# A change to a kernel

A Trainium2 kernel in raw Bass. Each change is traced through the code before it is run; then its result is given, and at the end why.

## The inputs

From the reference program:

~~~python
D_MODEL = 1024
BATCH = 1
SEQ = 512
DEPTH = 1
DEC_BATCH = 1
DEC_SEQ = 256
PAST_LEN = 128
A_GROUPS = 8
A_WIDTH = 512
A_CHUNK = 128
A_GROUP_DIM = A_WIDTH // A_GROUPS
HG_HEADS = 8
HG_DK = 128
HG_DV = 128
HG_WIDTH = HG_HEADS * HG_DK
HG_CHUNK = 32
N_IN = 2 * A_WIDTH + 5 * HG_WIDTH + 2 * D_MODEL
N_EXPERTS = 64
TOP_K = 6
N_GROUPS = 8
TOPK_GROUPS = 4
EXPERT_DIM = 256
SHARED_DIM = 256
ROUTED_SCALE = 2.5
MOE_BLOCK = 128
ALPHA = (2.0 * DEPTH) ** 0.25
BETA = (8.0 * DEPTH) ** -0.25
LN_EPS = 1e-5
RMS_EPS = 1e-6
kernel_name = "hybrid_gmlp_hgrn2_moe_encoder"
_drawn_inputs = setup_inputs
def setup_inputs(seed: int = 0) -> dict:
    key = jax.random.key(seed)
    ks = iter(jax.random.split(key, 40))
    nrm = lambda shape, s: jax.random.normal(next(ks), shape, jnp.float32) * s
    gain = lambda shape: 1.0 + nrm(shape, 0.02)
    L, D, E = DEPTH, D_MODEL, N_EXPERTS
    return {
        "x_prompt": nrm((BATCH, SEQ, D), 1.0),
        "x_sample": nrm((DEC_BATCH, DEC_SEQ, D), 1.0),
        "ln_in_g": gain((D,)),
        "ln_in_b": nrm((D,), 0.02),
        "w_in": nrm((L, D, N_IN), D ** -0.5),
        "a_ln_g": gain((L, A_WIDTH)),
        "a_ln_b": nrm((L, A_WIDTH), 0.02),
        "a_ws": nrm((L, A_GROUPS, A_CHUNK, A_CHUNK), A_CHUNK ** -0.5),
        "a_sb": gain((L, A_CHUNK, A_GROUPS)),
        "hg_lb_logits": nrm((2, L + 1, HG_WIDTH), 0.5),
        "hg_norm_g": gain((L, HG_WIDTH)),
        "w_pa": nrm((L, A_WIDTH, D), A_WIDTH ** -0.5 * BETA),
        "w_pb": nrm((L, HG_WIDTH, D), HG_WIDTH ** -0.5 * BETA),
        "w_o": nrm((L, D, D), D ** -0.5 * BETA),
        "ln1_g": gain((L, D)),
        "ln1_b": nrm((L, D), 0.02),
        "w_router": nrm((L, D, E), D ** -0.5),
        "router_bias": nrm((L, E), 0.01),
        "w_e_gate": nrm((L, E, D, EXPERT_DIM), D ** -0.5),
        "w_e_up": nrm((L, E, D, EXPERT_DIM), D ** -0.5),
        "w_e_down": nrm((L, E, EXPERT_DIM, D), EXPERT_DIM ** -0.5 * BETA),
        "w_sh_gate": nrm((L, D, SHARED_DIM), D ** -0.5),
        "w_sh_up": nrm((L, D, SHARED_DIM), D ** -0.5),
        "w_sh_down": nrm((L, SHARED_DIM, D), SHARED_DIM ** -0.5 * BETA),
        "ln2_g": gain((L, D)),
        "ln2_b": nrm((L, D), 0.02),
    }
def setup_inputs(seed=0):
    import zlib
    import numpy as np
    out = dict(_drawn_inputs(seed))
    spreads = {}
    factors = {'a_ln_g': 3.808,
     'a_ln_b': 4.451,
     'a_sb': 3.509,
     'hg_lb_logits': 2.811,
     'hg_norm_g': 4.383,
     'ln2_g': 2.851,
     'ln2_b': 2.806}
    for name, (base, spread) in spreads.items():
        noise = np.random.default_rng([zlib.crc32(name.encode()), seed]).standard_normal(out[name].shape)
        drawn = base * np.exp(spread * noise) if base else spread * noise
        out[name] = __import__('jax').numpy.asarray(drawn.astype(out[name].dtype))
    for name, factor in factors.items():
        out[name] = (out[name] * factor).astype(out[name].dtype)
    return out
~~~

## The kernel

This version passes the check below. Parts that the changes do not touch are left out, as marked.

~~~python
from contextlib import ExitStack
import numpy as np
import concourse.bass as bass
import concourse.mybir as mybir
F32 = mybir.dt.float32
I32 = mybir.dt.int32
U32 = mybir.dt.uint32
ALU = mybir.AluOpType
ACT = mybir.ActivationFunctionType
AX = mybir.AxisListType
P = 128
D = 1024
SEQ, DEC_SEQ = 512, 256
T = SEQ + DEC_SEQ
NT = T // P
NTP = SEQ // P
KC = D // P
# ... lines 18 to 21 left out
H = 8
DK = 128
LEVELS = 7
E = 64
EG = 8
TOPK = 6
TOPG = 4
F = 256
# ... lines 30 to 34 left out
def ranks_in_turn():
    large, middle, small = list(range(10, 0, -1)), list(range(11, 43)), list(range(63, 42, -1))
    first, small = small[:4], small[4:]
# ... lines 38 to 42 left out
NR = -(-STARTS[E] // UNITS)
ODD = NR % 2
# ... lines 45 to 52 left out
NREST = most_rest_blocks()
NCOL = NR + NREST + 1
STORES = 16 * ((NR - ODD) // 2)
GATHERS = STORES + 16
NB = 6
EW = 6 * D
SCALE = 2.5
ALPHA = 2.0 ** 0.25
# ... lines 61 to 65 left out
K_IDENT = 0
K_ONES = K_IDENT + P
K_TRI = K_ONES + P
K_IOTA = K_TRI + P
K_MASK = K_IOTA + P
K_IOTAP = K_MASK + LEVELS * P
K_RANK = K_IOTAP + 1
K_START = K_RANK + 1
K_ROOM = K_START + 1
K_DST = K_ROOM + 1
NCONST = K_DST + NT * TOPK
# ... lines 77 to 119 left out
        self.eng, self.sem, self.n = eng, sem, 0
    def link(self, ins):
        self.n += 1
        ins.then_inc(self.sem, 1)
        self.eng.wait_ge(self.sem, self.n)
# ... lines 125 to 128 left out
def build(nc, d):
    with ExitStack() as ctx:
# ... lines 131 to 134 left out
        def sem(name):
            return ctx.enter_context(nc.semaphore(name))
        con = sb("con", NCONST)
        rA = sb("rA", KC * T)
        rB = sb("rB", KC * T)
        rCD = sb("rCD", 2 * KC * T)
        rEF = sb("rEF", 2 * KC * T)
        aTr = sb("aTr", 4 * T)
        hw = sb("hw", 3 * KC * P)
        ew = sb("ew", 6 * D)
        rows = sb("rows", 2 * D)
# ... lines 146 to 150 left out
        lbw = sb("lbw", 4 * 4 * H)
# ... lines 152 to 157 left out
        bexp = sb("bexp", 2)
        nbi = sb("nbi", 8, I32)
        ident = con[:, K_IDENT:K_IDENT + P]
        ones = con[:, K_ONES:K_ONES + P]
        tri = con[:, K_TRI:K_TRI + P]
        iota = con[:, K_IOTA:K_IOTA + P]
        def slabs(ap, c):
            return ap.rearrange("p (c n) -> p c n", c=c)
# ... lines 166 to 172 left out
        x2 = slabs(rB[:, :], NT)
# ... lines 174 to 179 left out
        wsh = slabs(rCD[:, KC * D:KC * D + KC * 2 * F], KC)
# ... lines 181 to 186 left out
        acc = x1_back
        x2T = slabs(rEF[:, KC * T:], KC)
        aT = slabs(aTr[:, :], 4)
        wsh_d = slabs(aTr[:, 0:2 * D], 2)
# ... lines 191 to 201 left out
        def scratch(n, name="ew"):
            region = {"ew": ew, "hw": hw}[name]
            cut[name] += n
            assert cut[name] <= {"ew": 6 * D, "hw": 3 * D}[name]
            return region[:, cut[name] - n:cut[name]]
        NK = NT * TOPK
        wr_sb = slabs(hw[:, 2 * D:2 * D + KC * E], KC)
        lgT = hw[:, 2 * D + KC * E:2 * D + KC * E + P]
        onehot, work = scratch(NK * E), scratch(NK * E)
        score, select, posd = (scratch(NT * E) for _ in range(3))
        biased, allowed = scratch(E), scratch(E)
        def chosen_before(i):
            return select[:, 0:E] if i == 1 else posd[:, (i - 1) * E:i * E]
        best, second, gsum, gcnt, gmask = (scratch(EG) for _ in range(5))
# ... lines 216 to 240 stand in the diff
        xT = [slabs(aTr[:, n * D:(n + 1) * D], KC) for n in range(2)]
        yrow = [aTr[:, 2 * D:3 * D], hw[:, 2 * D:3 * D]]
# ... lines 243 to 248 stand in the diff
        tblti = rows[:, 6 * F + 3 * P:6 * F + 4 * P].bitcast(I32)
        tokcol, dstcol, gcol = nbi[:, 4:5], nbi[:, 5:6], nbi[:, 6:7].bitcast(F32)
        pg = ps("pg", 1024)
        pA = ps("pA", 1024)
        pB = ps("pB", 1024)
# ... lines 254 to 259 stand in the diff
            return pX[0:E, 0:P] if i < NT - 2 else pA[0:E, (i - NT + 2) * P:(i - NT + 3) * P]
        def turned_logits_at(i):
            return pX[:, 512:512 + E] if i < NT - 2 else pA[:, 512 + (i - NT + 2) * E:512 + (i - NT + 3) * E]
        def big_bank(fill):
            return (pg, pX)[(fill // 2) % 2 if fill < 4 else 0][:, (fill % 2) * 512:(fill % 2) * 512 + 512]
# ... lines 265 to 271 left out
        dve = sem("dve_chain")
# ... lines 273 to 308 left out
        pb_filled = sem("r_projected")
# ... lines 310 to 314 left out
        z_taken = sem("out_projection_taken")
        x2_ready = sem("x2_ready")
        x2_stored = sem("x2_stored")
        x2t_filled = sem("x2T_in_psum")
        x2t_evicted = sem("x2T_in_sbuf")
        s_wr = sem("router_loaded")
        s_wsh = sem("shared_expert_loaded")
        lg_filled = sem("logits_in_psum")
        lg_evicted = sem("logits_in_sbuf")
# ... lines 324 to 328 left out
        oh_ready = sem("slot_onehots_ready")
        ohp_ready = sem("place_onehots_ready")
        low_ready = sem("slots_ready")
        oh_used = sem("slot_onehots_used")
# ... lines 333 to 336 left out
        blk_ready = sem("turn_column_ready")
        blk_filled = sem("turn_row_in_psum")
        blki_ready = sem("turns_ready")
        rest_ready = sem("rest_column_ready")
        rest_filled = sem("rest_row_in_psum")
        resti_ready = sem("rest_experts_ready")
        tb_ready = sem("tables_ready")
        sh_gu = sem("shared_gate_up_in_psum")
        sh_silu = sem("shared_silu_ready")
        sh_h = sem("shared_hidden_ready")
        sh_ht = sem("shared_hiddenT_in_psum")
# ... lines 348 to 353 stand in the diff
        silu_ready = sem("silu_ready")
        h_ready = sem("hidden_ready")
        ht_filled = sem("hiddenT_in_psum")
        ht_ready = sem("hiddenT_ready")
        y_filled = sem("down_in_psum")
# ... lines 359 to 365 stand in the diff
        y_stored = [sem(f"y_scattered{n}") for n in range(2)]
        s_yb = [[sem(f"routed_rows_loaded{n}_{m}") for m in range(2)] for n in range(NB - 1)]
        half_added = sem("last_two_rows_added")
# ... lines 369 to 375 left out
        def _(sp):
            w_in = d["w_in"].rearrange("(p c) n -> p c n", c=KC)
            sp.dma_start(x_in[:, 0, :], d["x_prompt"][0:P, :]).then_inc(s_x[0], 16)
            sp.dma_start(con[:, :], d["consts"]).then_inc(s_con, 16)
            sp.dma_start(rows[:, 0:D], d["ln_in_g"].to_broadcast([P, D])).then_inc(s_rows, 16)
            sp.dma_start(rows[:, D:], d["ln_in_b"].to_broadcast([P, D])).then_inc(s_rows, 16)
# ... lines 382 to 401 left out
            sp.dma_start(rows[:, 0:AW], d["a_ln_g"].to_broadcast([P, AW])).then_inc(s_aln, 16)
            sp.dma_start(rows[:, AW:2 * AW], d["a_ln_b"].to_broadcast([P, AW])).then_inc(s_aln, 16)
# ... lines 404 to 424 left out
            with sp.Fori(1, KC) as f:
                sp.wait_ge(pa_filled, f)
                sp.dma_start(hw3[0][:, 0:4, :], w_pa[:, :, bass.ds(f * P, P)]).then_inc(s_pa, 16)
                sp.wait_ge(pb_filled, f)
# ... lines 429 to 431 left out
            sp.dma_start(wsh[:, :, 0:F], d["w_sh_gate"].rearrange("(p c) n -> p c n", c=KC)).then_inc(s_wsh, 16)
            sp.dma_start(wsh[:, :, F:], d["w_sh_up"].rearrange("(p c) n -> p c n", c=KC)).then_inc(s_wsh, 16)
            sp.dma_start(rows[:, 0:D], d["ln1_g"].to_broadcast([P, D])).then_inc(s_ln1, 16)
            sp.dma_start(rows[:, D:], d["ln1_b"].to_broadcast([P, D])).then_inc(s_ln1, 16)
# ... lines 436 to 438 left out
            sp.dma_start(wsh_d, d["w_sh_down"].rearrange("(j p) n -> p j n", p=P)).then_inc(s_wsh, 16)
# ... lines 440 to 443 left out
            for i in range(NT):
                sp.wait_ge(x2_ready, i + 1)
                sp.dma_start(d["x2_dram"][i * P:(i + 1) * P, :], x2[:, i, :]).then_inc(x2_stored, 16)
# ... lines 447 to 449 left out
                sp.dma_start(down_rows[n], d["w_e_down"][bass.ds(e, 1), :, :].rearrange("e p n -> (e p) n")).then_inc(s_wd[n], 16)
            def expert_in_turn(j):
                return sp.value_load(blki[0:1, j:j + 1], min_val=0, max_val=E - 1)
# ... lines 453 to 467 stand in the diff
            for t in range(NR):
                for j in range(E - NB):
                    if last_round(j) == t:
# ... lines 471 to 503 left out
            for i in range(NT):
# ... lines 505 to 507 left out
                sp.dma_start(dst, acc[:, i, :]).then_inc(out_stored, 16)
            sp.wait_ge(out_stored, 16 * NT)
        @block.tensor
        def _(pe):
            mm, tr = nc.tensor.matmul, nc.tensor.transpose
# ... lines 513 to 521 left out
            for n in range(5):
# ... lines 523 to 537 left out
                if n == 1:
                    pe.wait_ge(s_misc, 64)
                    tr(pX[:, 0:4 * H], lbraw[0:4 * H, :], ident[0:4 * H, 0:4 * H]).then_inc(lb_filled, 1)
# ... lines 541 to 677 left out
            def projections(f, first=False):
# ... lines 679 to 693 left out
                last.then_inc(pb_filled, 1)
# ... lines 695 to 699 left out
            def x2_transposed(i):
                pe.wait_ge(x2_ready, i + 1)
# ... lines 702 to 705 left out
                last.then_inc(x2t_filled, 1)
            def router(i):
                if i == 0:
                    pe.wait_ge(s_wr, 32)
                else:
                    pe.wait_ge(lg_evicted, i)
                if i == NT - 2:
                    pe.wait_ge(z_taken, NT - 1)
                pe.wait_ge(x2t_evicted, i + 1)
                for c in range(KC):
                    last = mm(logits_at(i), wr_sb[:, c, :], x2T[:, c, i * P:(i + 1) * P],
                              start=(c == 0), stop=(c == KC - 1))
                last.then_inc(lg_filled, 1)
            def router_turn(i):
                pe.wait_ge(lg_evicted, i + 1)
                if i >= 1:
                    pe.wait_ge(sc_ready, i)
                tr(turned_logits_at(i), lgT[0:E, :], ident[0:E, 0:E]).then_inc(lgt_filled, 1)
            pe.wait_ge(g_evicted, POST + 4 * KC)
            for i in range(NT):
                if i >= 2:
                    pe.wait_ge(z_taken, i - 1)
                for n in range(2):
# ... lines 729 to 764 stand in the diff
                    pe.wait_ge(sel_ready, min(i + 1, NT))
                    if i >= 2:
                        pe.wait_ge(before_ready, i - 1)
                    o = pA[:, i * E:(i + 1) * E]
                    if i < NT:
                        last = mm(o, tri, select[:, i * E:(i + 1) * E], start=True, stop=(i == 0))
                    if i >= 1:
                        last = mm(o, ones, chosen_before(i), start=(i == NT), stop=True)
                if end == NT + 1:
                    mm(pA[0:E, (NT + 1) * E:(NT + 2) * E], chosen_before(NT), ones[:, 0:E], start=True,
                       stop=True).then_inc(pos_filled, 1)
            def ranks():
                pe.wait_ge(key_ready, 1)
                mm(pA[:, 768:768 + E], ones[0:E, :], ahead[0:E, :], start=True, stop=True).then_inc(rank_filled, 1)
            def rooms_given():
                pe.wait_ge(match_ready, 1)
                mm(pA[:, 832:832 + E], starts_rep[0:E, :], match[0:E, :], start=True, stop=True)
# ... lines 782 to 820 stand in the diff
            more = E % NB
            used = len(range(more, E, NB))
            def gathered_turn(t):
# ... lines 824 to 826 left out
                for c in range(KC):
                    last = tr(pg[:, c * P:(c + 1) * P], xg[t % 2][:, c:D:KC], ident)
# ... lines 829 to 852 left out
            def down(t):
# ... lines 854 to 859 left out
                for m in range(2):
                    for k in range(2):
                        for j, o, w in pieces(t):
                            last = mm(pB[o:o + w, m * 512:(m + 1) * 512], hT[n][:, k, o:o + w],
                                      wd[j % NB][:, k, m * 512:(m + 1) * 512], start=(k == 0), stop=(k == 1))
                last.then_inc(y_filled, 1)
            gathered_turn(0)
            gathered_turn(1)
            for t in range(NR):
# ... lines 869 to 874 stand in the diff
            down(NR - 1)
            with pe.Fori(0, nrest) as r:
                pe.wait_ge(xt_ready, r + (NR + 1))
                pe.wait_ge(h_ready, r + NR)
                pe.wait_ge(s_wgu[more], r * 16 + 16 * (used + 1))
                for c in range(KC):
                    last = mm(gu[ODD][:, :], xT[ODD][:, c, :],
                              at(gate_up_home(more)[0], gate_up_home(more)[1] + c * F, [[2 * D, 2], [1, F]]),
# ... lines 883 to 919 left out
        def _(sc):
            fn = nc.scalar.activation
            def root(n, times):
                sc.wait_ge(var_ready, times)
                fn(std[:, 0:n], std[:, 0:n], ACT.Sqrt).then_inc(std_ready, 1)
            def x1_turned(i):
                root(1, i + 1)
                sc.wait_ge(t_filled, i + 1)
                fn(x1T[:, :, i * P:(i + 1) * P], slabs(pair[i % 2][:, :], KC), ACT.Copy).then_inc(t_evicted, 1)
# ... lines 929 to 932 left out
            for n, (dst, c0, func) in enumerate(outs):
                if n == 4:
                    sc.wait_ge(x1_stored, 16 * NT)
                for i in range(NT):
                    fill = n * NT + i
                    sc.wait_ge(g_filled, fill + 1)
                    fn(dst[:, i, c0:c0 + 512], big_bank(fill), func).then_inc(g_evicted, 1)
                if n == 1:
                    sc.wait_ge(lb_sub, 1)
                    fn(lbw[:, 2 * 4 * H:3 * 4 * H], lbw[:, 4 * H:2 * 4 * H], ACT.Exp).then_inc(lb_exp, 1)
                    sc.wait_ge(ws_filled, 1)
                    fn(wsT, slabs(pA[:, :], AG), ACT.Copy).then_inc(ws_evicted, 1)
                if n == 2:
                    root(NT, NT + 1)
            def head_gates(nxt, x):
# ... lines 948 to 950 left out
                fn(dst[:, n * HALF:(n + 1) * HALF], pg[:, n * 512:n * 512 + HALF],
                   ACT.Silu if m == 0 else ACT.Sigmoid).then_inc(g_evicted, 1)
            for x in range(6):
                head_gates(0, x)
            for i in range(NT):
                sc.wait_ge(t_filled, NT + i + 1)
                fn(aT[:, :, i * P:(i + 1) * P], slabs(pair[i % 2][:, 0:4 * P], 4), ACT.Copy).then_inc(t_evicted, 1)
            def clear_suffixes():
                rounds = 2 * T // P
                fn(slabs(hv("S", 2), rounds), bass.AP(ones.tensor, ones.offset, [
                    list(ones.ap[0]), [0, rounds], [1, P]]), ACT.Copy).then_inc(s_cleared, 1)
            def second_g(i):
                sc.wait_ge(g_filled, PRE + 6 * H + i + 1)
                fn(g_tok[:, i, 512:D], pg[:, (i % 2) * 512:(i % 2) * 512 + 512], ACT.Silu).then_inc(g_evicted, 1)
            def head(h, evict, last=False):
# ... lines 966 to 969 left out
                fn(keT, slabs(pair[0][:, :], 8), ACT.Copy).then_inc(ke_evicted, 1)
# ... lines 971 to 974 left out
                fn(o_tok[:, :, bass.ds(h * DK, DK)].rearrange("p (a b) k -> p a b k", a=2),
                   at(pair[0], 0, [[512, 2], [P, 3], [1, P]]), ACT.Copy).then_inc(o_evicted, 1)
# ... lines 977 to 980 left out
            def merge_gates(f):
                for x in range(4):
# ... lines 983 to 986 left out
                    fn(out, pg[:, n * 512:n * 512 + HALF], ACT.Sigmoid).then_inc(g_evicted, 1)
# ... lines 988 to 992 left out
            for i in range(NT):
                sc.wait_ge(rt_filled, i + 1)
                fn(rT[:, :, i * P:(i + 1) * P], slabs(pair[i % 2][:, :], KC), ACT.Copy).then_inc(rt_evicted, 1)
            def x2_turned(i):
                sc.wait_ge(x2t_filled, i + 1)
                fn(x2T[:, :, i * P:(i + 1) * P], slabs(pg[:, :], KC), ACT.Copy).then_inc(x2t_evicted, 1)
            def logits_out(i):
                sc.wait_ge(lg_filled, i + 1)
                if i >= 1:
                    sc.wait_ge(lgt_filled, i)
                fn(lgT[0:E, :], logits_at(i), ACT.Copy).then_inc(lg_evicted, 1)
            def scores(i):
# ... lines 1005 to 1039 stand in the diff
                sc.wait_ge(xt_filled, t + 1)
                if t >= 2:
                    sc.wait_ge(gu_filled, t - 1)
                fn(xT[t % 2], slabs(pg[:, :], KC), ACT.Copy).then_inc(xt_ready, 1)
            def silu(t):
# ... lines 1045 to 1048 left out
                fn(silu_g[n], gu[n][:, 0:F], ACT.Silu).then_inc(silu_ready, 1)
            def hidden_turned(t):
# ... lines 1051 to 1054 left out
                fn(hT[n], hTp[n], ACT.Copy).then_inc(ht_ready, 1)
            def weighted(t):
# ... lines 1057 to 1060 left out
                fn(yrow[n], pB[:, :], ACT.Copy, scale=tblg[:, t:t + 1]).then_inc(y_ready, 1)
# ... lines 1062 to 1071 left out
            with sc.Fori(0, nrest) as r:
                sc.wait_ge(gu_filled, r + (NR + 1))
                sc.wait_ge(h_ready, r + NR)
                fn(silu_g[ODD], gu[ODD][:, 0:F], ACT.Silu).then_inc(silu_ready, 1)
                sc.wait_ge(ht_filled, r + (NR + 1))
                sc.wait_ge(y_filled, r + NR)
                fn(hT[ODD], hTp[ODD], ACT.Copy).then_inc(ht_ready, 1)
# ... lines 1079 to 1081 left out
                fn(yrow[ODD], pB[:, :], ACT.Copy, scale=gcol).then_inc(y_ready, 1)
                sc.wait_ge(xt_filled, r + (NR + 2))
                sc.wait_ge(gu_filled, r + (NR + 1))
                fn(xT[ODD], slabs(pg[:, :], KC), ACT.Copy).then_inc(xt_ready, 1)
            for i in range(NT):
                sc.wait_ge(var_ready, 2 * NT + 3 + i)
                fn(std[:, i:i + 1], std[:, i:i + 1], ACT.Sqrt).then_inc(std_ready, 1)
        @block.vector
        def _(ve):
# ... lines 1091 to 1111 left out
            for i in range(NT):
# ... lines 1113 to 1119 left out
                normalised(x_in[:, i, :], 0, rows[:, D:]).then_inc(x1_ready, 1)
# ... lines 1121 to 1177 left out
                    last = v.tensor_scalar(hv("P", 2)[:, a * T:(a + 1) * T], sig_next[:, a * T:(a + 1) * T],
                                           lbc[:, bass.ds(h + a * H, 1)], lbs[:, bass.ds(h + a * H, 1)],
                                           ALU.mult, ALU.add)
# ... lines 1181 to 1199 left out
                    link(v.tensor_tensor(both("S", half, 0, half), both("S", half, 0, half),
                                         total(half, 2 * half - 1, 0), ALU.mult))
                    if j > 0:
                        ve.wait_ge(hg_filled, h * FILLS + (j + 1))
                    link(v.tensor_tensor(both("P", half, half, 0), both("P", half, half, 0),
                                         total(half, half - 1, half), ALU.mult))
# ... lines 1206 to 1214 left out
                v.tensor_tensor(hv("S", 2), hv("S", 2), hv("k", 2), ALU.mult).then_inc(ke_ready, 1)
# ... lines 1216 to 1258 left out
            with ve.Fori(0, KC) as f:
# ... lines 1260 to 1264 left out
                ve.wait_ge(pb_filled, f + 1)
# ... lines 1266 to 1272 left out
            def x2_tile(i):
                ve.wait_ge(of_filled, i + 1)
                ve.wait_ge(s_x[i], 32)
                v.scalar_tensor_tensor(out=x2[:, i, :], in0=x1_back[:, i, :], scalar=ALPHA, in1=pair[i % 2][:, :],
                                       op0=ALU.mult, op1=ALU.add).then_inc(z_taken, 1)
                ve.wait_ge(z_taken, i + 1)
                statistics(x2[:, i, :], 0, D)
                variances(1)
                centred(x2[:, i, :], 0, rows[:, 0:D])
                rooted(1)
# ... lines 1283 to 1295 stand in the diff
                return bass.AP(region_view.tensor, region_view.offset, [list(region_view.ap[0])] + dims)
            def group_scores(i):
                ve.wait_ge(sc_ready, i + 1)
                link(v.tensor_tensor(biased, score[:, i * E:(i + 1) * E], bias[:, :], ALU.add))
                link(v.tensor_reduce(best, slabs(biased, EG), AX.X, ALU.max))
                link(v.tensor_tensor(slabs(allowed, EG), slabs(biased, EG), per(best, [[1, EG], [0, E // EG]]), ALU.is_equal))
                link(v.tensor_reduce(gcnt, slabs(allowed, EG), AX.X, ALU.add))
                link(v.scalar_tensor_tensor(out=allowed, in0=allowed, scalar=-BIG, in1=biased, op0=ALU.mult, op1=ALU.add))
                link(v.tensor_reduce(second, slabs(allowed, EG), AX.X, ALU.max))
# ... lines 1305 to 1331 left out
            def expert_gates(i):
                mine, chosen = (r[:, i * TOPK * E:(i + 1) * TOPK * E] for r in (onehot, work))
                link(v.tensor_tensor(slabs(chosen, TOPK), slabs(mine, TOPK),
                                     per(score[:, i * E:(i + 1) * E], [[0, TOPK], [1, E]]), ALU.mult))
                link(v.tensor_reduce(gatew, slabs(chosen, TOPK), AX.X, ALU.add))
                link(v.tensor_reduce(wsum, gatew, AX.X, ALU.add))
                link(v.reciprocal(wsum, wsum))
                link(v.tensor_scalar(gate[:, i * TOPK:(i + 1) * TOPK], gatew, SCALE, wsum, ALU.mult, ALU.mult))
            def routed(i):
                group_scores(i)
# ... lines 1342 to 1348 stand in the diff
                link(v.tensor_scalar(keycol[low_e], pA[0:E, (NT + 1) * E:(NT + 1) * E + 1], float(E),
                                     con[0:E, K_IOTAP:K_IOTAP + 1], ALU.mult, ALU.subtract))
                link(v.scalar_tensor_tensor(out=keyrow[low_e], in0=cnt[low_e], scalar=float(E), in1=iota[low_e, 0:E],
                                            op0=ALU.mult, op1=ALU.subtract))
                v.tensor_scalar(ahead[low_e], keyrow[low_e], keycol[low_e], None, ALU.is_lt).then_inc(key_ready, 1)
                ve.wait_ge(rank_filled, 1)
                v.tensor_scalar(match[low_e], pA[0:E, 768:768 + E], con[0:E, K_RANK:K_RANK + 1], None,
                                ALU.is_equal).then_inc(match_ready, 1)
                ve.wait_ge(match_ready, 1)
# ... lines 1358 to 1363 stand in the diff
                link(v.scalar_tensor_tensor(out=rest, in0=cnt, scalar=float(P - 1), in1=room, op0=ALU.add, op1=ALU.subtract))
                link(v.tensor_scalar(resti_n.bitcast(I32), rest, 0.0, None, ALU.max))
                link(v.tensor_scalar(resti_n.bitcast(I32), resti_n.bitcast(I32), 7, None, ALU.logical_shift_right))
                link(v.tensor_copy(rest, resti_n.bitcast(I32)))
                link(v.tensor_tensor_scan(incl, ones[:, 0:E], rest, 0.0, ALU.mult, ALU.add))
                link(v.tensor_tensor(shift, incl, rest, ALU.subtract))
                link(v.scalar_tensor_tensor(out=shift, in0=shift, scalar=float(P), in1=room, op0=ALU.mult, op1=ALU.subtract))
                link(v.scalar_tensor_tensor(out=shift, in0=shift, scalar=float(NR * P), in1=base, op0=ALU.add, op1=ALU.subtract))
                link(v.tensor_tensor(slabs(beyond, NT), slabs(pA[:, 0:NT * E], NT), per(room, [[0, NT], [1, E]]), ALU.is_ge))
# ... lines 1373 to 1384 stand in the diff
                link(v.tensor_copy(slotl.bitcast(I32), slot))
                link(v.tensor_scalar(sloth.bitcast(I32), slotl.bitcast(I32), 7, None, ALU.logical_shift_right))
# ... lines 1387 to 1437 stand in the diff
            link(v.scalar_tensor_tensor(out=tbld[:, 0:NCOL], in0=pg[:, 0:NCOL], scalar=-1.0, in1=tbld[:, 0:NCOL],
# ... lines 1439 to 1446 stand in the diff
                n = t % 2
                ve.wait_ge(silu_ready, t + 1)
                if t >= 2:
                    ve.wait_ge(ht_filled, t - 1)
                v.tensor_tensor(hid[n], silu_g[n], gu[n][:, F:2 * F], ALU.mult).then_inc(h_ready, 1)
            for t in range(NR):
                hidden(t)
            with ve.Fori(0, nrest) as r:
# ... lines 1455 to 1458 left out
                v.tensor_tensor(hid[ODD], silu_g[ODD], gu[ODD][:, F:2 * F], ALU.mult).then_inc(h_ready, 1)
            def summed(i):
                ve.wait_ge(half_added, i + 1)
                v.tensor_tensor(acc[:, i, :], acc[:, i, :], land[i % (NB - 1)][:, TOPK - 2, :], ALU.add).then_inc(yb_used, 1)
                ve.wait_ge(yb_used, i + 1)
                ve.wait_ge(sum_filled, i + 1)
                v.tensor_tensor(acc[:, i, :], acc[:, i, :], pairY[i % 2][:, :], ALU.add).then_inc(sum_taken, 1)
# ... lines 1466 to 1471 left out
            def finished(i):
# ... lines 1473 to 1475 left out
                normalised(acc[:, i, :], i, ln2[:, D:2 * D]).then_inc(out_ready, 1)
            summed(0)
            for i in range(1, NT):
                summed(i)
                finished(i - 1)
            finished(NT - 1)
# ... lines 1482 to 1497 stand in the diff
                if t >= 2:
                    po.wait_ge(xt_filled, t - 1)
                g.indirect_dma_start(xg[t % 2], None, d["x2_dram"], bass.IndirectOffsetOnAxis(tblti[:, t:t + 1], 0),
                                     bounds_check=T - 1, oob_is_err=False).then_inc(xg_loaded[t % 2], 16)
            def scatter(t):
                po.wait_ge(y_ready, t + 1)
# ... lines 1504 to 1514 left out
            with po.Fori(0, nrest) as r:
                po.wait_ge(xt_filled, r + (NR + 1))
# ... lines 1517 to 1519 left out
                po.wait_ge(y_ready, r + (NR + 1))
# ... lines 1521 to 1524 left out
            for i in range(NT):
                n = i % (NB - 1)
                po.wait_ge(s_yb[n][1], 16 * (i // (NB - 1) + 1))
# ... lines 1528 to 1533 left out
def kernel(**inputs):
# ... lines 1535 to 1545 left out
    gate, up, down = (arrays.pop(name) for name in ("w_e_gate", "w_e_up", "w_e_down"))
# ... lines 1547 to 1559 left out
~~~

## The check

Each version is built for the chip and then run in the instruction-level simulator with its race detector on. The run must end, and the outputs must be finite and agree with the reference within bounds. A version can fail by a data race, a semaphore race, a deadlock, NaN or inf, wrong values, a read of memory that it has not written, or a refusal by the build. The simulator fills memory that was never written with NaN and refuses most reads of bytes that still belong to an earlier tile.

## Change 1, to the kernel above

~~~diff
--- before.py
+++ after.py
@@ -216,25 +216,29 @@
         gtop, gidx, gidxf, etop, eidx, eidxf = (scratch(8) for _ in range(6))
         gatew, wsum = scratch(TOPK), scratch(1)
         slot, slotl, sloth = (scratch(NK) for _ in range(3))
-        gate, low, high = (scratch(NK, "hw") for _ in range(3))
+        pairs_in = scratch(2 * NK, "hw")
+        gate = pairs_in[:, NK:]
+        high = scratch(NK, "hw")
+        low = lbw[:, 64:64 + NK]
         starts_rep, rooms_rep = scratch(P, "hw"), scratch(P, "hw")
         keyrow, ahead, match, given, over = (work[:, n * E:(n + 1) * E] for n in range(5))
         base, room = given, work[:, 5 * E:6 * E]
-        rest, resti_n, incl, shift = (work[:, n * E:(n + 1) * E] for n in range(6, 10))
+        rest, resti_n, shift = (work[:, n * E:(n + 1) * E] for n in range(6, 9))
+        incl, spent = allowed, biased
         keycol = second[:, 0:1]
         beyond = work[:, 10 * E:(10 + NT) * E]
         OH = P + 2 * NCOL
-        OH_FLIGHT = EW // OH
+        OH_FLIGHT = 2 * D // OH
         def oh_place(x):
-            return rCD[:, (x % OH_FLIGHT) * OH:][:, 0:P]
+            return hw[:, (x % OH_FLIGHT) * OH:][:, 0:P]
         def oh_block(x):
-            return rCD[:, (x % OH_FLIGHT) * OH + P:][:, 0:2 * NCOL]
-        weights = (rA[:, :], ew[:, :], rEF[:, EW:], rCD[:, EW:], rCD[:, 0:EW], rB[:, :])
+            return hw[:, (x % OH_FLIGHT) * OH + P:][:, 0:2 * NCOL]
+        weights = (rA[:, :], rCD[:, 0:EW], rB[:, :], ew[:, :], rEF[:, EW:], rCD[:, EW:])
         gate_up = [w[:, 0:4 * D] for w in weights]
         down_rows = [w[:, 4 * D:6 * D] for w in weights]
         wd = [slabs(w[:, 4 * D:6 * D], 2) for w in weights]
         def gate_up_home(n):
-            return ((rA, 0), (ew, 0), (rEF, EW), (rCD, EW), (rCD, 0), (rB, 0))[n]
+            return ((rA, 0), (rCD, 0), (rB, 0), (ew, 0), (rEF, EW), (rCD, EW))[n]
         land = [slabs(weights[n], TOPK) for n in range(NB - 1)]
         ln2 = weights[NB - 1][:, 0:2 * D]
         xg = [hw[:, n * D:(n + 1) * D] for n in range(2)]
@@ -243,6 +247,8 @@
         silu_g = [rows[:, n * F:(n + 1) * F] for n in range(2)]
         hid = [rows[:, (2 + n) * F:(3 + n) * F] for n in range(2)]
         hT = [slabs(rows[:, (4 + n) * F:(5 + n) * F], 2) for n in range(2)]
+        sh_hT = [slabs(r, 2) for r in (rows[:, 4 * F:5 * F], rows[:, 5 * F:6 * F], *(
+            aTr[:, 2 * D + n * F:2 * D + (n + 1) * F] for n in range(4)))]
         tblg = rows[:, 6 * F:6 * F + P]
         tbld = rows[:, 6 * F + P:6 * F + 2 * P]
         tbldi = rows[:, 6 * F + 2 * P:6 * F + 3 * P].bitcast(I32)
@@ -254,6 +260,7 @@
         pX = ps("pX", 1024)
         pair = [pA, pB]
         pairY = [pB, pX]
+        sh_out = [pX[:, 0:512], pB[:, 0:512]]
         gu = [pA[:, n * 512:(n + 1) * 512] for n in range(2)]
         hTp = [slabs(pX[:, n * 512:n * 512 + F], 2) for n in range(2)]
         def logits_at(i):
@@ -348,6 +355,7 @@
         sh_hte = sem("shared_hiddenT_ready")
         sh_y = sem("shared_down_in_psum")
         sh_acc = sem("shared_added")
+        acc_ready = sem("residual_scaled")
         s_wgu = [sem(f"w_gate_up_loaded{n}") for n in range(NB)]
         s_wd = [sem(f"w_down_loaded{n}") for n in range(NB)]
         gu_filled = sem("gate_up_in_psum")
@@ -359,7 +367,6 @@
         rest_free = sem("rest_weights_used")
         y_ready = sem("y_ready")
         gc_ready = sem("gate_column_ready")
-        xg_clear = sem("gather_buffer_cleared")
         xg_loaded = [sem(f"rows_gathered{n}") for n in range(2)]
         xt_filled = sem("gathered_T_in_psum")
         xt_ready = sem("gathered_T_ready")
@@ -453,15 +460,14 @@
             sp.wait_ge(blki_ready, 1)
             sp.wait_ge(of_filled, NT)
             for j in range(NB):
-                if j == 1:
+                if j == 2:
+                    sp.wait_ge(x2_stored, 16 * NT)
+                    sp.wait_ge(x2t_filled, NT)
+                    sp.wait_ge(acc_ready, NT)
+                if j == 3:
                     sp.wait_ge(oh_ready, 1)
-                if j == 2:
+                if j == 4:
                     sp.wait_ge(sh_gu, NT)
-                if j == 4:
-                    sp.wait_ge(oh_used, NK)
-                if j == 5:
-                    sp.wait_ge(sh_acc, NT)
-                    sp.wait_ge(x2_stored, 16 * NT)
                 e = expert_in_turn(j)
                 load_gate_up(e, j)
                 load_down(e, j)
@@ -729,36 +735,45 @@
                     for c in range(KC):
                         if i == 0 and n == 0:
                             pe.wait_ge(m_ready, c + 1)
+                        if i >= 2 and n == 0 and c == KC // 2:
+                            router_turn(i - 2)
                         last = mm(pair[i % 2][:, n * 512:(n + 1) * 512], mT[:, c, i * P:(i + 1) * P],
                                   wo_sb[:, c, n * 512:(n + 1) * 512], start=(c == 0), stop=(c == KC - 1))
                     if n == 0:
                         if i >= 1:
                             x2_transposed(i - 1)
-                        if i >= 2:
-                            router_turn(i - 2)
                 last.then_inc(of_filled, 1)
                 if i >= 1:
                     router(i - 1)
-            def shared_up(i):
-                for c in range(KC):
-                    last = mm(pX[:, 0:512], x2T[:, c, i * P:(i + 1) * P], wsh[:, c, :],
+            def shared_up(i, first=0, end=KC):
+                if first == 0:
+                    if i == 0:
+                        pe.wait_ge(s_wsh, 48)
+                        pe.wait_ge(lg_evicted, NT - 2)
+                    if i == 1:
+                        pe.wait_ge(z_taken, NT)
+                    if i >= 2:
+                        pe.wait_ge(sh_h, i - 1)
+                for c in range(first, end):
+                    last = mm(sh_out[i % 2], x2T[:, c, i * P:(i + 1) * P], wsh[:, c, :],
                               start=(c == 0), stop=(c == KC - 1))
-                last.then_inc(sh_gu, 1)
+                if end == KC:
+                    last.then_inc(sh_gu, 1)
             def shared_turn(i):
                 pe.wait_ge(sh_h, i + 1)
                 if i >= 1:
                     pe.wait_ge(sh_hte, i)
                 for j in range(2):
-                    last = tr(pX[:, 512 + j * P:512 + (j + 1) * P], hid[0][:, j * P:(j + 1) * P], ident)
+                    last = tr(pX[:, 512 + j * P:512 + (j + 1) * P], hid[i % 2][:, j * P:(j + 1) * P], ident)
                 last.then_inc(sh_ht, 1)
             def shared_down(i):
-                pe.wait_ge(sh_hte, i + 1)
-                if i >= 1:
-                    pe.wait_ge(sh_acc, i)
+                pe.wait_ge(sh_hte, NT if i == 1 else i + 1)
+                if i >= 2:
+                    pe.wait_ge(sh_acc, i - 1)
                 for n in range(2):
                     for j in range(2):
-                        last = mm(pB[:, n * 512:(n + 1) * 512], hT[0][:, j, :], wsh_d[:, j, n * 512:(n + 1) * 512],
-                                  start=(j == 0), stop=(j == 1))
+                        last = mm(pairY[i % 2][:, n * 512:(n + 1) * 512], sh_hT[i][:, j, :],
+                                  wsh_d[:, j, n * 512:(n + 1) * 512], start=(j == 0), stop=(j == 1))
                 last.then_inc(sh_y, 1)
             def positions(first, end):
                 for i in range(first, end):
@@ -782,39 +797,43 @@
                 mm(pA[:, 896:896 + E], rooms_rep[0:E, :], match[0:E, :], start=True, stop=True).then_inc(room_filled, 1)
             def slot_tables(first, end):
                 for x in range(first, end):
-                    pe.wait_ge(oh_ready, 2 * x + 2)
+                    pe.wait_ge(oh_ready, x + 1)
                     pe.wait_ge(ohp_ready, x + 1)
                     mm(pg[:, 0:2 * NCOL], oh_place(x), oh_block(x), start=(x == 0),
                        stop=(x == NT * TOPK - 1)).then_inc(oh_used, 1)
-            pe.wait_ge(s_wsh, 48)
-            shared_up(0)
+            shared_up(0, 0, 2)
+            router_turn(NT - 2)
+            shared_up(0, 2, 4)
             x2_transposed(NT - 1)
-            router_turn(NT - 2)
+            shared_up(0, 4, 6)
+            router(NT - 1)
+            shared_up(0, 6, KC)
+            router_turn(NT - 1)
+            shared_up(1)
+            positions(0, 4)
             shared_turn(0)
-            router(NT - 1)
-            for i in range(1, NT):
+            shared_up(2, 0, 2)
+            positions(4, NT + 1)
+            shared_up(2, 2, 4)
+            ranks()
+            shared_up(2, 4, 6)
+            rooms_given()
+            shared_up(2, 6, KC)
+            pe.wait_ge(blk_ready, 1)
+            tr(pg[0:1, 512:512 + E], bexp[0:E, 0:1], ident[0:E, 0:E]).then_inc(blk_filled, 1)
+            shared_turn(1)
+            for i in range(3, NT):
                 shared_up(i)
-                if i == 1:
-                    router_turn(NT - 1)
-                if i == 2:
-                    positions(4, NT + 1)
-                if i == NT - 1:
-                    slot_tables(0, 12)
-                shared_down(i - 1)
-                shared_turn(i)
-                if i == 1:
-                    positions(0, 4)
-                if i == 2:
-                    ranks()
-                    rooms_given()
-                if i == 3:
-                    pe.wait_ge(blk_ready, 1)
-                    tr(pg[0:1, 512:512 + E], bexp[0:E, 0:1], ident[0:E, 0:E]).then_inc(blk_filled, 1)
-            slot_tables(12, 24)
-            shared_down(NT - 1)
-            slot_tables(24, NT * TOPK)
-            pe.wait_ge(rest_ready, 1)
-            tr(pg[0:1, 640:640 + P], bexp[:, 1:2], ident).then_inc(rest_filled, 1)
+                shared_turn(i - 1)
+            slot_tables(0, 8)
+            shared_turn(NT - 1)
+            for i in range(NT):
+                shared_down(i)
+                if i < 4:
+                    slot_tables(8 + 7 * i, 15 + 7 * i)
+                if i == 4:
+                    pe.wait_ge(rest_ready, 1)
+                    tr(pg[0:1, 640:640 + P], bexp[:, 1:2], ident).then_inc(rest_filled, 1)
             pe.wait_ge(tb_ready, 1)
             pe.wait_ge(resti_ready, 1)
             nrest = pe.value_load(nbi[0:1, 0:1], min_val=1, max_val=NREST)
@@ -869,6 +888,8 @@
                 up(t)
                 if t >= 1:
                     down(t - 1)
+                if t == 0:
+                    pe.wait_ge(sh_acc, NT)
                 hidden_turn(t)
                 if t + 2 <= NR:
                     gathered_turn(t + 2)
@@ -1005,35 +1026,31 @@
                 sc.wait_ge(lgt_filled, i + 1)
                 fn(score[:, i * E:(i + 1) * E], turned_logits_at(i), ACT.Sigmoid).then_inc(sc_ready, 1)
             for i in range(NT):
-                if i >= 1:
-                    x2_turned(i - 1)
                 if i >= 2:
                     scores(i - 2)
                 if i >= 1:
+                    x2_turned(i - 1)
                     logits_out(i - 1)
                 root(1, NT + 3 + i)
             def shared_silu(i):
                 sc.wait_ge(sh_gu, i + 1)
                 if i == 0:
                     sc.wait_ge(x2_ready, NT)
-                else:
-                    sc.wait_ge(sh_h, i)
-                fn(silu_g[0], pX[:, 0:F], ACT.Silu).then_inc(sh_silu, 1)
+                if i >= 2:
+                    sc.wait_ge(sh_h, i - 1)
+                fn(silu_g[i % 2], sh_out[i % 2][:, 0:F], ACT.Silu).then_inc(sh_silu, 1)
             def shared_turned(i):
                 sc.wait_ge(sh_ht, i + 1)
-                if i >= 1:
-                    sc.wait_ge(sh_y, i)
-                fn(hT[0], slabs(pX[:, 512:512 + F], 2), ACT.Copy).then_inc(sh_hte, 1)
+                fn(sh_hT[i], slabs(pX[:, 512:512 + F], 2), ACT.Copy).then_inc(sh_hte, 1)
+            scores(NT - 2)
+            x2_turned(NT - 1)
+            logits_out(NT - 1)
+            scores(NT - 1)
             shared_silu(0)
-            x2_turned(NT - 1)
-            scores(NT - 2)
-            shared_turned(0)
-            logits_out(NT - 1)
             for i in range(1, NT):
                 shared_silu(i)
-                if i == 1:
-                    scores(NT - 1)
-                shared_turned(i)
+                shared_turned(i - 1)
+            shared_turned(NT - 1)
             sc.wait_ge(tb_ready, 1)
             nrest = sc.value_load(nbi[0:1, 0:1], min_val=1, max_val=NREST)
             def gathered(t):
@@ -1283,13 +1300,14 @@
                 normalised(x2[:, i, :], 0, rows[:, D:]).then_inc(x2_ready, 1)
             def shared_hidden(i):
                 ve.wait_ge(sh_silu, i + 1)
-                if i >= 1:
-                    ve.wait_ge(sh_ht, i)
-                v.tensor_tensor(hid[0], silu_g[0], pX[:, F:2 * F], ALU.mult).then_inc(sh_h, 1)
+                if i >= 2:
+                    ve.wait_ge(sh_ht, i - 1)
+                v.tensor_tensor(hid[i % 2], silu_g[i % 2], sh_out[i % 2][:, F:2 * F], ALU.mult).then_inc(sh_h, 1)
             def shared_added(i):
                 ve.wait_ge(sh_y, i + 1)
-                v.scalar_tensor_tensor(out=acc[:, i, :], in0=x2[:, i, :], scalar=ALPHA, in1=pB[:, :],
-                                       op0=ALU.mult, op1=ALU.add).then_inc(sh_acc, 1)
+                if i == 0:
+                    ve.wait_ge(acc_ready, NT)
+                v.tensor_tensor(acc[:, i, :], acc[:, i, :], pairY[i % 2][:, :], ALU.add).then_inc(sh_acc, 1)
             def v3(ap, b, c):
                 return ap.rearrange("p (a b c) -> p a b c", b=b, c=c)
             def per(region_view, dims):
@@ -1342,7 +1360,7 @@
                 group_choice()
                 expert_choice(i)
                 expert_gates(i)
-            def slots():
+            def turns():
                 ve.wait_ge(pos_filled, 1)
                 cnt = pA[:, NT * E:(NT + 1) * E]
                 low_e = slice(0, E)
@@ -1358,6 +1376,8 @@
                 link(v.tensor_tensor(over[low_e], match[low_e], iota[low_e, 0:E], ALU.mult))
                 v.tensor_reduce(bexp[0:E, 0:1], over[low_e], AX.X, ALU.add).then_inc(blk_ready, 1)
                 ve.wait_ge(blk_ready, 1)
+            def slots():
+                cnt = pA[:, NT * E:(NT + 1) * E]
                 ve.wait_ge(room_filled, 1)
                 link(v.tensor_copy(base, pA[:, 832:832 + E]))
                 link(v.tensor_copy(room, pA[:, 896:896 + E]))
@@ -1373,12 +1393,6 @@
                 link(v.tensor_tensor(slabs(beyond, NT), slabs(beyond, NT), per(shift, [[0, NT], [1, E]]), ALU.mult))
                 link(v.tensor_tensor(slabs(posd, NT), slabs(pA[:, 0:NT * E], NT), per(base, [[0, NT], [1, E]]), ALU.add))
                 link(v.tensor_tensor(posd, posd, beyond, ALU.add))
-                link(v.tensor_scalar(over, incl, con[:, K_IOTAP:K_IOTAP + 1], None, ALU.is_le))
-                link(v.tensor_reduce(bexp[:, 1:2], over, AX.X, ALU.add))
-                v.tensor_scalar(bexp[:, 1:2], bexp[:, 1:2], float(E - 1), None, ALU.min).then_inc(rest_ready, 1)
-                link(v.tensor_copy(nbi[0:1, 0:1], incl[0:1, E - 1:E]))
-                link(v.tensor_scalar(nbi[0:1, 1:2], nbi[0:1, 0:1], 16.0, float(STORES), ALU.mult, ALU.add))
-                link(v.tensor_scalar(nbi[0:1, 2:3], nbi[0:1, 0:1], 16.0, float(GATHERS), ALU.mult, ALU.add))
                 link(v.tensor_tensor(v3(work, TOPK, E), v3(onehot, TOPK, E),
                                      per(posd, [[E, NT], [0, TOPK], [1, E]]), ALU.mult))
                 link(v.tensor_reduce(slot, slabs(work, NK), AX.X, ALU.add))
@@ -1387,51 +1401,54 @@
                 link(v.tensor_scalar(slotl.bitcast(I32), slotl.bitcast(I32), P - 1, None, ALU.bitwise_and))
                 v.tensor_copy(low, slotl.bitcast(I32)).then_inc(low_ready, 1)
                 link(v.tensor_copy(high, sloth.bitcast(I32)))
+            def rest_blocks():
+                link(v.tensor_scalar(spent, incl, con[:, K_IOTAP:K_IOTAP + 1], None, ALU.is_le))
+                link(v.tensor_reduce(bexp[:, 1:2], spent, AX.X, ALU.add))
+                v.tensor_scalar(bexp[:, 1:2], bexp[:, 1:2], float(E - 1), None, ALU.min).then_inc(rest_ready, 1)
+                link(v.tensor_copy(nbi[0:1, 0:1], incl[0:1, E - 1:E]))
+                link(v.tensor_scalar(nbi[0:1, 1:2], nbi[0:1, 0:1], 16.0, float(STORES), ALU.mult, ALU.add))
+                link(v.tensor_scalar(nbi[0:1, 2:3], nbi[0:1, 0:1], 16.0, float(GATHERS), ALU.mult, ALU.add))
             def slot_onehots(x):
                 if x >= OH_FLIGHT:
                     ve.wait_ge(oh_used, x - OH_FLIGHT + 1)
-                blocks = iota[:, 0:NCOL]
-                v.tensor_scalar(oh_block(x)[:, 0:NCOL], blocks, high[:, x:x + 1],
-                                con[:, K_DST + x:K_DST + x + 1], ALU.is_equal, ALU.mult).then_inc(oh_ready, 1)
-                v.tensor_scalar(oh_block(x)[:, NCOL:], blocks, high[:, x:x + 1], gate[:, x:x + 1],
-                                ALU.is_equal, ALU.mult).then_inc(oh_ready, 1)
+                v.scalar_tensor_tensor(out=slabs(oh_block(x), 2), in0=per(iota, [[0, 2], [1, NCOL]]), scalar=high[:, x:x + 1],
+                                       in1=per(pairs_in[:, x:x + 1], [[NK, 2], [0, NCOL]]),
+                                       op0=ALU.is_equal, op1=ALU.mult).then_inc(oh_ready, 1)
             ve.wait_ge(s_ln1, 32)
             ve.wait_ge(s_wr, 32)
             for rep, col in ((starts_rep, K_START), (rooms_rep, K_ROOM)):
                 link(v.tensor_scalar(rep[0:E], ones[0:E, :], con[0:E, col:col + 1], None, ALU.mult))
+            link(v.tensor_copy(pairs_in[:, 0:NK], con[:, K_DST:K_DST + NK]))
             for i in range(NT):
                 x2_tile(i)
-                if 2 <= i < NT - 1:
-                    routed(i - 2)
-            shared_hidden(0)
-            routed(NT - 3)
+                if 1 <= i < NT - 1:
+                    routed(i - 1)
             group_scores(NT - 2)
             group_choice()
-            shared_hidden(1)
-            shared_added(0)
             expert_choice(NT - 2)
-            expert_gates(NT - 2)
             group_scores(NT - 1)
             group_choice()
+            shared_hidden(0)
             expert_choice(NT - 1)
-            shared_hidden(2)
-            expert_gates(NT - 1)
-            shared_added(1)
-            slots()
-            shared_hidden(3)
-            shared_added(2)
+            turns()
+            shared_hidden(1)
             ve.wait_ge(blk_filled, 1)
             v.tensor_copy(blki[0:1, 0:E], pg[0:1, 512:512 + E]).then_inc(blki_ready, 1)
+            shared_hidden(2)
+            slots()
+            expert_gates(NT - 2)
+            expert_gates(NT - 1)
+            rest_blocks()
+            shared_hidden(3)
             for x in range(NK):
-                if x == 10:
+                if x == 4:
                     shared_hidden(4)
-                if x == 18:
-                    shared_added(3)
-                if x == 30:
+                if x == 6:
                     shared_hidden(5)
+                if x in (15, 22, 29):
+                    shared_added((x - 15) // 7)
                 slot_onehots(x)
-            shared_added(4)
-            shared_added(5)
+            shared_added(3)
             ve.wait_ge(oh_used, NK)
             link(v.tensor_copy(tblg[:, 0:NCOL], pg[:, NCOL:2 * NCOL]))
             link(v.tensor_scalar(tbld[:, 0:NCOL], pg[:, 0:NCOL], 0.5, float(NOWHERE), ALU.is_lt, ALU.mult))
@@ -1439,8 +1456,10 @@
                                         op0=ALU.add, op1=ALU.add))
             link(v.tensor_copy(tbldi[:, 0:NCOL], tbld[:, 0:NCOL]))
             v.tensor_scalar(tblti[:, 0:NCOL], tbldi[:, 0:NCOL], 3, None, ALU.logical_shift_right).then_inc(tb_ready, 1)
+            shared_added(NT - 2)
             ve.wait_ge(rest_filled, 1)
             v.tensor_copy(resti[0:1, 0:P], pg[0:1, 640:640 + P]).then_inc(resti_ready, 1)
+            shared_added(NT - 1)
             ve.wait_ge(tb_ready, 1)
             nrest = ve.value_load(nbi[0:1, 0:1], min_val=1, max_val=NREST)
             def hidden(t):
@@ -1482,16 +1501,15 @@
         @block.gpsimd
         def _(po):
             g = nc.gpsimd
-            po.wait_ge(pb_filled, KC)
-            for n in range(2):
-                g.memset(xg[n], 0.0).then_inc(xg_clear, 1)
+            for i in range(NT):
+                po.wait_ge(x2_ready, i + 1)
+                g.tensor_scalar(acc[:, i, :], x2[:, i, :], ALPHA, None, ALU.mult).then_inc(acc_ready, 1)
             po.wait_ge(low_ready, 1)
             for x in range(NT * TOPK):
                 if x >= OH_FLIGHT:
                     po.wait_ge(oh_used, x - OH_FLIGHT + 1)
                 g.tensor_scalar(oh_place(x), iota, low[:, x:x + 1], None, ALU.is_equal).then_inc(ohp_ready, 1)
             po.wait_ge(x2_stored, 16 * NT)
-            po.wait_ge(xg_clear, 2)
             po.wait_ge(tb_ready, 1)
             nrest = po.value_load(nbi[0:1, 0:1], min_val=1, max_val=NREST)
             def gather(t):
~~~

### Trace

1. The hunks in order.
- Layout: `pairs_in` (72 columns of hw) holds destinations and `gate`; `low` goes to `lbw[:, 64:100]`; `incl, spent` alias `allowed, biased`; one-hots move from rCD to `hw[:, 0:2*D]`; the `weights` homes are permuted.
- `sh_hT` gets six buffers (rows, aTr); `sh_out` alternates pX bank 0 and pB bank 0.
- Semaphores: `acc_ready` added, `xg_clear` removed.
- SP: the waits before weight loads j=1..5 change.
- PE: `router_turn` sits inside an output projection; the shared expert is double-buffered; tables are interleaved; a `sh_acc` wait is added at t=0.
- ACT: `scores` before `x2_turned`; shared stages skewed.
- DVE: `slots` split into `turns`, `slots`, `rest_blocks`; one instruction per one-hot pair; `shared_added` in place.
- GpSimd: the memsets become `acc = ALPHA*x2`.

2. Sizes. NT=6 and NK=36. The hw scratch was 3*36+256=364 columns and is now 72+36+256=364. `lbw` has 128 columns, so 64:100 fits. `aTr` is 4*768=3072 columns; four F-wide pieces from 2048 end at 3072. Each of six weight homes is still 6144 columns, and `gate_up_home` matches `weights` entry by entry, so `more`=4 is (rEF, EW) in both.

3. Output loop: can it deadlock? DVE i=1 runs `routed(0)`, needing sc_ready 1. ACT i=2 does `scores(0)` first, needing lgt_filled 1. PE i=2 needs z_taken 1, then `router_turn(0)` at c=4 with lg_evicted 1, given by ACT at i=1. None needs `x2_tile(2)`. At i=5, PE needs z_taken 4 and turns 3; ACT `scores(3)` releases DVE `routed(3)`. `router(4)` needs z_taken 5, which `x2_tile(4)` gave before `routed(3)`. ACT's `logits_out(4)` and root follow, and `x2_tile(5)` runs. No cycle. The turn writes pX bank 1 amid an accumulation in pA or pB, so no open group's bits are cleared; `last` is reassigned by the next `mm`.

4. After the loop. `shared_up(0)` writes pX bank 0 after lg_evicted 4, the eviction of the last logits there. `router_turn(4)` writes pA bank 1 after z_taken 5 (via `router(4)`) and sc_ready 4. `router(5)` writes pA bank 0 after lg_evicted 5. `shared_up(1)` writes pB after z_taken 6. Positions start on pA bank 0 after `router_turn(5)` waited for lg_evicted 6. `shared_turn(0)` takes pX bank 1 after sc_ready 4.

5. Shared buffers. `shared_up(i)` for i>=2 waits sh_h i-1, the reader of the same bank two tiles back. `shared_silu(i)` waits the same value for `silu_g[i%2]`. `shared_hidden(i)` waits sh_ht i-1, so `hid[i%2]` is free. `shared_turn(i)` waits sh_hte i for pX bank 1. The middle trip i=3 uses sh_h 2, sh_ht 2 and sh_hte 3; each names the right previous user. Rows are overwritten only after `x2_ready, NT`.

6. `shared_down(0)` fills all of pB; tile 5's `sh_out` in pB was read under sh_h 6, awaited by `shared_turn(5)`. `shared_down(1)` fills all of pX; `sh_hte, NT` covers bank 1 and sh_h covers bank 0. Tile 2 waits sh_acc 1, tile 5 waits 4. In the routed phase `hidden_turn(0)` reuses pX: is tile 5's sum still being read? `pe.wait_ge(sh_acc, NT)` stands before it, and `down(0)` on pB comes later. pA needs only tb_ready.

7. Does the reordered DVE stream deadlock? `shared_hidden(0)` needs sh_silu 1, after ACT `scores(5)`, which needs only earlier PE work. `turns` needs pos_filled: PE passes `shared_turn(0)` with sh_h 1. `shared_hidden(1)` follows; PE's block transpose needs only blk_ready. `shared_hidden(3)` needs `shared_up(3)`, which needs sh_h 2.

8. `shared_hidden(4)` comes at x=4, while PE starts `slot_tables(0, 8)` only after `shared_turn(4)`, so `OH_FLIGHT` must be at least 4. The definition of STARTS, on which NR rests, is left out, but `tblg` holds P columns and takes NCOL of them: NCOL<=128, OH<=384, and 2048//384=5. That closes. `shared_hidden(5)` at x=6 needs `shared_up(5)`, already issued ahead of `slot_tables`; should x=5 need oh_used 1, PE supplies it once sh_h is 5.

9. Interleave: 0-7, then 8-14, 15-21, 22-28, 29-35, 36 in all. At DVE x=15 `shared_added(0)` needs sh_y 1, issued before table 8. At x=22 it needs sh_y 2, before table 15. At x=29 it needs sh_y 3, whose sh_acc 1 came at x=15. `shared_down(3)` needs sh_acc 2, given at x=22. `shared_down(4)` needs sh_acc 3, from x=29. The rest transpose then runs; `shared_added(4)` precedes DVE's rest_filled wait. No cycle.

10. One-hot instruction. `in1` is [[NK,2],[0,NCOL]] from column x: dst x, then gate x at x+36. `in0` repeats iota twice and the output is two NCOL halves, the order the table reads expect. Both tensor inputs start at partition 0, which avoids the quadrant hazard in the Trainium skill's Vector engine page. One increment per x matches `oh_ready, x + 1`. Destinations are copied before the loop; gates 4 and 5 come before x=0.

11. Scratch lifetimes. `expert_gates(4)` and `(5)` write work chunks 24E..36E after `slots` has reduced `work` into `slot`; their inputs onehot and score are not written by the printed part of `slots`. `incl` in `allowed` survives the gates, which write work, gatew, wsum and gate. `rest_blocks` ends before the first one-hot. `low` lands in lbw on DVE after the head loops that read lower bounds, and `low_ready` orders GpSimd.

12. SP loads. j=1 (rCD lower half) no longer holds one-hots; of_filled ends the projection reads. j=2 is rB=x2: store, PE transposes and GpSimd readers are all awaited. j=3 is ew: oh_ready 1 follows every printed scratch use. j=4 and 5 are x2T and wsh: sh_gu NT ends both. The printed homes of x2, x2T and wsh agree; where acc lies is left out, but no printed use conflicts.

13. GpSimd: the acc slice i is written after `x2_ready, i + 1`, so DVE's `x1_back` read is over. It is an SBUF-only operation. DVE waits `acc_ready, NT` before the first add. ALPHA*x2 plus the down result is the old sum.

14. The memset of xg is gone; do skipped gather rows read NaN? xg is hw[:, 0:2048], filled with one-hots up to OH_FLIGHT*OH and with older weight tiles beyond. The loads that fill the tail are partly left out; `hw3` tiles of KC*P columns served the earlier phases, so finite leftovers are indicated. Skipped rows affect only their own token rows, whose gate is 0. Gather starts after tb_ready, which follows oh_used NK, so it does not race the one-hots.

15. Table reads from pg bank 0 follow oh_used NK, while the rest transpose writes bank 1. The block row there was copied before rest_ready. yrow, xT and `wsh_d` overlap in aTr, but ACT writes them after PE counts that follow `shared_down(5)`, and the Trainium skill says matmuls complete in program order.

16. No fault found. The riskiest access is pX reused by `hidden_turn(0)` after `shared_added(5)`; `pe.wait_ge(sh_acc, NT)` closes it. The residual doubt is the uncleared gather buffer's tail. The forecast is a pass.

Verdict before the run: it passes the check (chance of passing: 84 in 100).

### Result

The version passed the check. It also gave the right result on a Trainium2 chip.

## Why change 1 passed

A near version failed with a data race:

~~~text
RaceCondition: Single-core race (core 0)
WRITE(ew) without proper synchronization with prior op READ(ew) which is DVE instruction #804, but this WRITE is only synchronized with DVE instructions through #797. The current op is SDMA packets on HWDGE queue of SP (qSPDynamicHW) engines 0,1,2,3,4,5,6,7,8,9,10,11,12,13,14,15 (#111 on engine 0).
[cut]
~~~

From that version to this one:

~~~diff
--- before.py
+++ after.py
@@ -1439,4 +1439,5 @@
             expert_gates(NT - 2)
             expert_gates(NT - 1)
+            rest_blocks()
             shared_hidden(3)
             for x in range(NK):
@@ -1444,9 +1445,9 @@
                     shared_hidden(4)
                 if x == 6:
-                    rest_blocks()
                     shared_hidden(5)
+                if x in (15, 22, 29):
+                    shared_added((x - 15) // 7)
                 slot_onehots(x)
-            for i in range(4):
-                shared_added(i)
+            shared_added(3)
             ve.wait_ge(oh_used, NK)
             link(v.tensor_copy(tblg[:, 0:NCOL], pg[:, NCOL:2 * NCOL]))
~~~

The place most easily broken is the load into `ew`. It became weight home 3, and SP guards it with `if j == 3:` and `sp.wait_ge(oh_ready, 1)`. That count is met by the first one-hot, so every DVE use of `ew` scratch must stand before `slot_onehots(0)`. The change aliases `incl, spent = allowed, biased`, both cut from `ew`, and moves their last readers into `rest_blocks()`. The passing order calls `rest_blocks()` after the gates and before `for x in range(NK):`. The one-hots themselves read `iota`, `high` and `pairs_in` from `con` and `hw`, not from `ew`.

The near version called `rest_blocks()` at `x == 6`, after six one-hots. Its message has a WRITE(ew) by SP's DMA queue, ordered only through DVE #797, against a READ(ew) by DVE #804. Likely #797 is one-hot 0. Counting one-hots 1 to 3, `shared_hidden(4)` and one-hots 4 and 5 then makes #804 `link(v.tensor_scalar(spent, incl, ...))`. The message names no source line, but `rest_blocks()` is the moved call whose printed reads lie in `ew`.

The repair also moves `shared_added(0)` to `shared_added(2)` into the one-hot loop. That cures a second fault, which the message does not report. With all of them after the loop, PE's `shared_down(2)` would wait for `sh_acc` 1 with only 22 tables used, while DVE could not finish its 36 one-hots without more `oh_used` counts. That is a deadlock by reading; the near run was stopped by the race.

The deciding rule comes from the code and the message: a wait covers only what was issued up to the instruction that raised the count. The later links in `rest_blocks` hold back DVE, not SP.

The trace in hindsight. Steps 11 and 12 decided it: "`rest_blocks` ends before the first one-hot", and "oh_ready 1 follows every printed scratch use". The near run confirms that pairing. Step 9, which placed the adds at x=15, 22 and 29, covers the other lines of the repair. Step 16 ranked another access, pX under `hidden_turn(0)`, as riskiest.

Step 15 is false in "yrow, xT and `wsh_d` overlap in aTr": `wsh_d` and `xT` share columns 0 to 2*D, while `yrow[0]` is 2*D to 3*D, over `sh_hT` 2 to 5, and `yrow[1]` is in `hw`. Its ordering argument still holds.

Step 14 rested on left-out lines and a guess, "finite leftovers are indicated"; the pass settles that no failing NaN arose in this run. Step 12 left the place of `acc` open; no conflict appeared.

To carry over. When a weight load reuses a scratch region under a wait on one early increment, check that every reader and writer of that region on the engine that gives the increment, aliases included, is issued before the compute instruction that gives it, and that this engine has by then waited for the readers and writers on other engines and DMA queues.
